# A change to a kernel

A Trainium2 kernel in Tile. Each change is traced through the code before it is run; then its result is given, and at the end why.

## The inputs

From the reference program:

~~~python
D_MODEL = 1024
BATCH = 1
SEQ = 1024
DEPTH = 1
GRID_W = 64
HEAD_DIM = 64
N_HEADS_DIL = 8
N_HEADS_NA = 8
WIDTH_DIL = N_HEADS_DIL * HEAD_DIM
WIDTH_NA = N_HEADS_NA * HEAD_DIM
DIL_PATTERNS = ((128, 1), (512, 4), (2048, 16))
QUERY_BLOCK = 64
NA_ROWS_MAX = 8
NA_COLS = 16
T5_BUCKETS = 32
T5_MAX_DISTANCE = 1024
D_FF = 2816
CONV_WIDTH = 3
RMS_EPS = 1e-6
IN_SPLITS = (WIDTH_DIL, WIDTH_DIL, WIDTH_DIL, WIDTH_NA, WIDTH_NA, WIDTH_NA, D_MODEL, D_MODEL)
IN_COLS = sum(IN_SPLITS)
kernel_name = "hybrid_dilated_neighbourhood_gated_encoder"
_drawn_inputs = setup_inputs
def setup_inputs(seed: int = 0) -> dict:
    key = jax.random.key(seed)
    ks = jax.random.split(key, 20)
    f32 = jnp.float32
    nrm = lambda k, shape, s: (jax.random.normal(k, shape, f32) * s)
    return {
        "x": nrm(ks[0], (BATCH, SEQ, D_MODEL), 1.0),
        "c": nrm(ks[1], (BATCH, D_MODEL), 1.0),
        "w_ada": nrm(ks[2], (DEPTH, D_MODEL, 6 * D_MODEL), D_MODEL ** -0.5),
        "b_ada": nrm(ks[3], (DEPTH, 6 * D_MODEL), 0.02),
        "g_mix": 1.0 + nrm(ks[4], (DEPTH, D_MODEL), 0.02),
        "w_in": nrm(ks[5], (DEPTH, D_MODEL, IN_COLS), D_MODEL ** -0.5),
        "rel_bias": nrm(ks[6], (T5_BUCKETS, N_HEADS_DIL), 0.5),
        "na_rpb": nrm(ks[7], (DEPTH, N_HEADS_NA, 2 * NA_ROWS_MAX - 1, 2 * NA_COLS - 1), 0.5),
        "w_branch_dil": nrm(ks[8], (DEPTH, WIDTH_DIL, D_MODEL), WIDTH_DIL ** -0.5),
        "w_branch_na": nrm(ks[9], (DEPTH, WIDTH_NA, D_MODEL), WIDTH_NA ** -0.5),
        "w_out": nrm(ks[10], (DEPTH, D_MODEL, D_MODEL), D_MODEL ** -0.5),
        "g_ffn": 1.0 + nrm(ks[11], (DEPTH, D_MODEL), 0.02),
        "w_up": nrm(ks[12], (DEPTH, D_MODEL, 2 * D_FF), D_MODEL ** -0.5),
        "conv_w": nrm(ks[13], (DEPTH, CONV_WIDTH, 2 * D_FF), CONV_WIDTH ** -0.5),
        "conv_b": nrm(ks[14], (DEPTH, 2 * D_FF), 0.01),
        "w_down": nrm(ks[15], (DEPTH, D_FF, D_MODEL), D_FF ** -0.5),
        "g_final": 1.0 + nrm(ks[16], (D_MODEL,), 0.02),
    }
def setup_inputs(seed=0):
    import zlib
    import numpy as np
    out = dict(_drawn_inputs(seed))
    spreads = {}
    factors = {'g_mix': 8.0, 'g_ffn': 4.053, 'conv_b': 21.502, 'g_final': 8.289}
    for name, (base, spread) in spreads.items():
        noise = np.random.default_rng([zlib.crc32(name.encode()), seed]).standard_normal(out[name].shape)
        drawn = base * np.exp(spread * noise) if base else spread * noise
        out[name] = __import__('jax').numpy.asarray(drawn.astype(out[name].dtype))
    for name, factor in factors.items():
        out[name] = (out[name] * factor).astype(out[name].dtype)
    return out
~~~

## The kernel

This version passes the check below. Parts that the changes do not touch are left out, as marked.

~~~python
import collections
import contextlib
import math
import itertools
import numpy as np
import concourse.bass as bass
from concourse import mybir
FT = mybir.dt.float32
FR = mybir.dt.float32r
AF = mybir.ActivationFunctionType
OP = mybir.AluOpType
PSUM = bass.MemoryType.PSUM
# ... lines 13 to 23 left out
def hybrid_encoder(tc, xT, c, w_ada, small, w_in, p1_bias, p23_bias, na_bias, ln2_mult, ident, w_br, w_out,
# ... lines 25 to 308 left out
    with tc.manual_schedule(engines={e.engine for e in (sp, act, dve, pool, pe)}):
# ... lines 310 to 865 left out
    with tc.manual_schedule(engines={e.engine for e in (pe, act, dve)}):
# ... lines 867 to 916 left out
    with tc.tile_pool(name="gate", bufs=1, reuse_waits="tile") as work:
        sp_order.enter_context(tc.manual_schedule(engines={sp.engine}))
# ... lines 919 to 927 left out
        sp_order.enter_context(tc.manual_schedule(engines={e.engine for e in (sp, act, dve, pool, pe)}))
# ... lines 929 to 1133 left out
    last_conv, first_st = [], {}
# ... lines 1135 to 1219 left out
    late_mm.enter_context(tc.manual_schedule(engines={pe.engine}))
# ... lines 1221 to 1233 left out
    with tc.tile_pool(name="up", bufs=2, reuse_waits="tile") as work:
# ... lines 1235 to 1247 left out
        def up_products(t, st, seq=range(7)):
            u, ys = [{}, {}], {}
            def done(i, hf, src):
                u[i][hf] = src
                if t == FF - 1:
                    if len(u[0]) + len(u[1]) == 4:
                        last_conv.append(lambda: [finish(i, 1) for i in range(2)])
# ... lines 1255 to 1295 left out
        with tc.manual_schedule(engines={act.engine, dve.engine, pool.engine}):
# ... lines 1297 to 1320 left out
            t2_split(3)
            t1_sum(0)
            scale(5)
            t1_sum(1)
            t1_split(0)
            scale(6)
            t1_split(1)
            t1_sum(2)
            t1_sum(3)
            t1_split(2)
            t1_split(3)
            for k in range(4):
                t_split("T3", k, m2[k], dshift[:, k:k + 1])
            for k in range(4):
                late["B22"].append((half_tile(FR), half_tile(FR)))
                shifted(m2[4 + k], shift2[:, 4 + k:5 + k], *late["B22"][k])
            for k in range(4):
                dve.tensor_tensor(m1[4 + k], m1[4 + k], t2[k], OP.subtract)
                late["T4"].append((half_tile(FR), half_tile(FR)))
                operand(m1[4 + k], *late["T4"][k], pool)
        for g in gens[:2]:
            advance(g)
        late_mm.close()
        for t in range(FF):
            nxt = iter(())
            if t + 2 < FF:
                raw[t + 2] = up_load(t + 2)
            if 0 < t < FF - 1:
                nxt = a_operands(raw.pop(t + 1), 4, s_home, sts[t + 1], last=t + 2 == FF,
                                 w_at=None if t == 1 else 0, spot=extra if t == 1 else None)
                next(nxt)
            elif t == 0:
                nxt = prep[1]
            for j in gens[t] if t < 3 else up_products(t, sts[t]):
                if j in (((2, 5), (2, 3, 5))[t] if t < 2 else (1, 2, 5)):
                    next(nxt, None)
                if t == FF - 2 and j == 1:
                    more = b_operands(0, movs[0])
                    next(more)
                if t == FF - 2 and j == 4:
                    next(more)
                if t == FF - 2 and j == 6:
                    order = contextlib.ExitStack()
                    order.enter_context(tc.manual_schedule(engines={act.engine, dve.engine}))
                    next(more)
                if t == FF - 1 and j == 0:
                    first = a_operands(down_load(*jobs[0]), G, lambda t: (work1[t], 3), first_st)
                    oppool2.release()
                    work2 = tc.alloc_tile_pool(name="down2", bufs=1, side="right", reuse_waits="tile")
                    reserve(work2, [("B11", 4096, G)] + [(n + e, 2048, G) for n in ("T3", "T1", "T2") for e in "hl"])
                if t == FF - 1 and j in (1, 2, 3):
                    next(more)
                if t == FF - 1 and j == 2:
                    next(first)
    up1.release()
    for p in oppools[::-1]:
        p.release()
    x3 = {}
    def x3_load(q):
        for m, hf in ((q + 4, 1), (q, 0), (q, 1), (q + 4, 0)):
            x3[m, hf] = load_x(x_scr, hf, m)
    work1 = {n: tc.alloc_tile_pool(name=n, bufs=1, reuse_waits="tile") for n in ("wsh", "wsl", "B21", "B22", "T4")}
    for n in ("wsh", "wsl"):
        reserve(work1[n], ((n, 3072, 3),))
    for n in ("B21", "B22", "T4"):
        reserve(work1[n], [(n + e, 2048, G) for e in "hl"])
    ends = {}
    sts = [first_st] + [{} for _ in jobs[1:]]
    for _ in range(3):
        next(first)
        next(more)
    order.close()
    sp_order = contextlib.ExitStack()
    sp_order.enter_context(tc.manual_schedule(engines={sp.engine}))
    x3_load(0)
    for n, (g0, q) in enumerate(jobs):
        nxt = iter(())
        if n + 1 < len(jobs):
            nxt = a_operands(down_load(*jobs[n + 1]), G, lambda t: (work1[t], 3), sts[n + 1])
        if n < 3:
# ... lines 1401 to 1415 stand in the diff
        raw = wpool.tile([128, KT, 128], FT, name="wraw")
        sp.dma_start(raw[:, :4].rearrange("p (a b) m -> p a b m", a=2),
                     w_down[m].rearrange("p (a b) m -> p a b m", a=2)[:, :, 9:11])
        w = big([128, 2, 4, 128], FR)
        split(raw[:, :4], w[:, 0], w[:, 1], dve)
        return w[:, 0], w[:, 1]
    def end_norm(hf, cs, bc, m):
        xx = x3[m, hf][:, cs]
        dve.scalar_tensor_tensor(xx, xx, g_fin[:, m:m + 1], bc, OP.mult, OP.mult)
        sp.dma_start(out[m][:, halves[hf]][:, cs], xx)
    end_w = {m: end_weights(m) for m in range(2)}
    before = None
    with tc.manual_schedule(engines={dve.engine}):
        for hf, cs in ((0, slice(0, 512)), (1, slice(0, 256)), (1, slice(256, 512))):
            n = cs.stop - cs.start
            late = []
            for m in range(KT):
                if hf == 0 and m + 2 < KT:
                    end_w[m + 2] = end_weights(m + 2)
                p = ps.tile([128, 512], FT, name="pj", bufs=6)[:, :n]
                product(p, end_w[m], lambda i: [t[:, cs] for t in ends[hf, i]], n=4)
                xx = x3[m, hf][:, cs]
                dve.scalar_tensor_tensor(xx, p, ada[:, 40 + m:41 + m], xx, OP.mult, OP.add)
                if before and m >= 1:
                    end_norm(*before, m - 1)
                sq = wide()[:, :n]
                act.activation(sq, xx, AF.Square)
                if m == 0:
                    sqa = sq
                elif m < 6:
                    pool.tensor_tensor(sqa, sqa, sq, OP.add)
                else:
                    late.append(sq)
            if before:
                for m in range(KT - 1, KT):
                    end_norm(*before, m)
            pcol = ps.tile([128, 512], FT, name="pcol")
            late.insert(0, sqa)
            for i, sq in enumerate(late):
                add_sums(pcol, sq, i == 0, i == len(late) - 1, n // 128)
            before = hf, cs, bcast(rstd_of(pcol, n // 128), ps, "pbc", n // 128)[:, :n]
        hf, cs, bc = before
        y = {m: wide().rearrange("p (t s) -> p t s", t=2) for m in range(0, KT, 2)}
        for m in range(KT):
            yy, xx = y[m // 2 * 2][:, m % 2], x3[m, hf][:, cs]
            if m < 8:
                dve.scalar_tensor_tensor(yy, xx, g_fin[:, m:m + 1], bc, OP.mult, OP.mult)
            else:
                act.activation(xx, xx, AF.Copy, scale=g_fin[:, m:m + 1])
                pool.tensor_tensor(yy, xx, bc, OP.mult)
        for m in (0,2,4,6):
            (act if m == 2 else sp).dma_start(out[m:m + 2, :, halves[hf]][:, :, cs].rearrange("t p s -> p t s"), y[m])
    for p in (work2, spare, mxpool, *list(work1.values())[::-1], keep, ps, dram, wpool, const):
        p.release()
_POS = np.array([4 * t + r for r in range(4) for t in range(256)])
def _bucket(rel):
    n, exact = 16, 8
    a = np.abs(rel)
    af = np.maximum(a, 1).astype(np.float32)
    large = exact + (np.log(af / np.float32(exact)) / np.float32(math.log(1024 / exact))
                     * np.float32(n - exact)).astype(np.int32)
    large = np.minimum(large, n - 1)
    return np.where(rel > 0, n, 0) + np.where(a < exact, a, large)
def _p1_index():
    p = np.arange(128)[:, None]
    def window(u0, u1):
        r, u = np.divmod(np.arange(4 * (u1 - u0)), u1 - u0)
        rel = 4 * (u0 + u - 16 - p % 32) + r - p // 32
        return np.where(np.abs(rel) <= 64, _bucket(rel), 32)
    none = np.full((128, 64), 32)
    return np.concatenate([none, window(32, 48), window(0, 32), window(32, 64), window(16, 32), none], axis=1)
def _p23_index():
    p, u = np.arange(128)[:, None], np.arange(384)[None, :]
    dt = u - 128 - p
    near, far = np.abs(dt) <= 64, dt % 4 == 0
    return np.where(near | far, _bucket(4 * dt), 32), np.where(near & far, math.log(2.0), 0.0).astype(np.float32)
def _na_index():
    parts = []
    p = np.arange(128)[:, None]
    for cb in range(4):
# ... lines 1496 to 1553 left out
~~~

## The check

Each version is built for the chip and then run in the instruction-level simulator with its race detector on. The run must end, and the outputs must be finite and agree with the reference within bounds. A version can fail by a data race, a semaphore race, a deadlock, NaN or inf, wrong values, a read of memory that it has not written, or a refusal by the build. The simulator fills memory that was never written with NaN and refuses most reads of bytes that still belong to an earlier tile. Tile gives a tile its slot at its first write; tiles of one tag take their slots in the order in which the code first writes them, while other ready work may be reordered; a deadlock over slots is found when the kernel is built. The race detector takes semaphore waits and drains, with what follows from them, as order. Queue order serves between TensorE's matmuls and transposes, except in the row-tile case below; on another engine it does not order a compute instruction's write after an earlier compute instruction's read, whatever the distance. It also counts as data races, when nothing orders them, two engines on one PSUM bank and 32-partition quadrant, reads included; two matmuls from different row tiles of one tiling mode into one bank and quadrant; and two Pool instructions in which different Q7 cores both read or both write the same 16 partitions, the cores being counted from each operand's start partition. A wait on an engine's compute instruction covers its earlier compute instructions. Most reads of SBUF or PSUM bytes last written under another tensor's name are refused, padding included.

## Change 1, to the kernel above

~~~diff
--- before.py
+++ after.py
@@ -1401,15 +1401,15 @@
             x3_load(n + 1)
         if n == 2:
             sp_order.close()
-        if n == 0:
-            with tc.manual_schedule(engines={act.engine, dve.engine}):
-                last_conv[0]()
         if q == 2:
             more = b_operands(g0 + G, movs[g0 + G]) if g0 + G < 9 else end_operands(ends)
         for j in products(sts[n], G, lambda b, k: movs[g0][b][k], lambda i, hf, src: acc(q + 4 * i, hf, src),
                           in_psum=True):
             if j in (0, 1, 2, 5):
                 next(nxt, None)
+            if n == 0 and j == 4:
+                with tc.manual_schedule(engines={act.engine, dve.engine}):
+                    last_conv[0]()
             if q == 2 and j in (0, 3, 5) or q == 3 and j > 0:
                 next(more)
     def end_weights(m):
~~~

### Trace

1. Hunk by hunk.
   - Removed: at `n == 0`, after `x3_load(1)` and before the first down product, the call `last_conv[0]()` inside `tc.manual_schedule(engines={act.engine, dve.engine})`.
   - Added: the same call under the same schedule, inside `for j in products(...)`, when `n == 0 and j == 4`, after that trip's `next(nxt, None)` test.
   - Touched: the closure's `finish(0, 1)` and `finish(1, 1)`, the `u` sources they read, any temporaries they take, and the order of ACT and DVE instructions around job 0. No shape, index or semaphore is written in the diff.

2. Does the closure still run exactly once? `last_conv` gets its entry in `done` at `t == FF - 1` when `len(u[0]) + len(u[1]) == 4`, so after the fourth source. The up product loop uses `seq=range(7)`, and the down loop tests j from 0 to 5 and `j > 0`, which fits seven product steps. For n = 0 the value j = 4 is met once and for n = 1 onward the guard is false. `if n == 0 and j == 4` therefore replaces one call by one call.

3. Late binding: the lambda is `[finish(i, 1) for i in range(2)]`, with its own `i`. The closure keeps `u` and `t` of its `up_products` frame, and t there is a parameter. Neither the new `j` nor `n` is in that frame. Nothing is rebound between the old place and the new.

4. Who reads what the last convolution writes? It ends hidden group t = FF - 1. D_FF = 2816 gives 22 tiles of 128, one per t, so FF = 22 and the last t is 21. `end_weights` takes `[:, :, 9:11]` of w_down, in two halves, so tiles 9, 10, 20 and 21 go to the end products. `g0 + G < 9` with a three-slot reserve suggests G = 3 and g0 = 0, 3, 6.

5. Does job 0 need the last group? Its moving operands are `movs[g0][b][k]` with g0 = 0, built by `b_operands(0, movs[0])`; its steps ran in the up loop and in `for _ in range(3)`, before either placement. They were complete without the last convolution. `more` is reassigned only at `q == 2`, to group 3, then 6, then `end_operands(ends)`. That last one is the first reader of the last group and comes long after n = 0. The data edge from `finish` to `end_operands` keeps its code order.

6. Trips of n = 0. j = 0, 1, 2: `next(nxt, None)` prepares job 1's stationary operands, formerly after the convolution, now before. j = 3: nothing. j = 4: the convolution. j = 5: `next(nxt, None)`. j = 6: nothing unless q is 3. If jobs start at q = 0, no `next(more)` occurs here. The inputs of `nxt` are raw w_down loads, independent of the hidden state.

7. Could the sources held in `u` starve PSUM? The printed end loop shows `pj` with `bufs=6`, and `pcol` and `pbc` beside it: 8 banks if the latter have one each. If `u[0][1]` and `u[1][1]` are PSUM tiles, two of six stay held while products 0 to 4 are traced, leaving four. Five products would then need recycling within four slots. Whether `products(..., in_psum=True)` keeps more than four banks before j = 4 is decided in lines left out. ACT and DVE are manually ordered only within the new block, and `order.close()` precedes the loop, so the printed lines do not show the convolution pinned behind all earlier `acc` reads. The question stays open as a deadlock risk.

8. Could the sources or temporaries lie in memory given away? The `up` pool and `up1` are closed before both placements, and `work1` already reserves and writes (`next(first)`) before the old call. Among the new writes ahead of the convolution are job 1's operands in `work1[t]`, and `acc` data. Tile keeps a wait for accesses to live tiles; the bodies of `finish` and `acc` are left out. No printed line puts `u` under a `work1` slot.

9. Bank conflicts: ACT or DVE reading `u` while PE writes job 0 products uses different tiles, and the Trainium skill's PSUM page keeps the hazard to the same bank and quadrant. Two live PSUM tiles are padded to separate banks, so the later read shares no bank with the new products.

10. Operands are the same instructions on the same engines, so the hardware rules are untouched. Values are unchanged, since `acc` for job 0 and `finish` write different tensors.

11. Weighing: the only failure with a mechanism is a slot cycle in `pj` or in a shared temporary tag, which printed lines do not establish. The riskiest access is the delayed read of the sources in `u` behind five products; the closure's output is first read through `end_operands(ends)`, within g0 = 6. The forecast is a pass, with deadlock as the main alternative.

Verdict before the run: it passes the check (chance of passing: 64 in 100).

### Result

The version passed the check.

## Why change 1 passed

A near version produced NaN or inf:

~~~text
NonfiniteError: as_7994 has 131072 nan elements, 100%
~~~

From that version to this one:

~~~diff
--- before.py
+++ after.py
@@ -1408,4 +1408,7 @@
             if j in (0, 1, 2, 5):
                 next(nxt, None)
+            if n == 0 and j == 4:
+                with tc.manual_schedule(engines={act.engine, dve.engine}):
+                    last_conv[0]()
             if q == 2 and j in (0, 3, 5) or q == 3 and j > 0:
                 next(more)
~~~

`last_conv[0]()` is the only printed call that runs `[finish(i, 1) for i in range(2)]`, the work stored when `t == FF - 1`. The change could most easily break by dropping that call or placing it after its first reader. The guard `if n == 0 and j == 4:` fires once, in the first job, and its block issues the finish.

That job multiplies `movs[0]`, which does not need the last hidden group. That group is covered by the end weights (`9:11` of `w_down`) and most likely first read through `end_operands(ends)`. `more` becomes that generator only at `q == 2`, when `g0 + G < 9` fails. The finish is therefore written before its reader in code order, and Tile orders the pair.

The near version differs only in lacking these three lines, so the stored closure never runs. Its message, `as_7994 has 131072 nan elements, 100%`, fits memory that was never written, which the simulator fills with NaN. That `as_7994` lies on the `end_operands` path is likely; the message does not name the reader. For `as_7994`, the rule that deciding memory must be written before use comes from the check's NaN fill.

On a chip. No chip run of this version is shown, and a pass in the simulator leaves that open.

The trace in hindsight. Steps 2 and 5 decided it: one call replaces one call, and the first reader comes much later. Step 2 stopped at the count and did not say that losing the call would leave unwritten memory and NaN, which the near run shows. The result settles the doubts of steps 7 and 8 for the build and simulator: no slot deadlock over the held sources, and no refused read of reused bytes. Step 4's G = 3, step 6's start at q = 0, step 8's bodies of `finish` and `acc`, and step 10's claim that they write different tensors rested on left-out lines or inference. Step 2's seven product steps were also inferred; the pass confirms only that j = 4 is reached.

To carry over. When a deferred closure's call is moved into a generator loop, check that its guard fires exactly once and that the call still comes before the first reader of what it writes.
